# A change to a kernel

A Trainium2 kernel in raw Bass. Each change is traced through the code before it is run; then its result is given, and at the end why.

## The inputs

From the reference program:

~~~python
D_MODEL = 1024
BATCH = 1
SEQ = 1024
DEPTH = 2
DEC_BATCH = 1
DEC_SEQ = 32
PAST_LEN = 2048
CHUNK = 64
A_HEADS = 4
A_HEAD_DIM = 64
A_WIDTH = A_HEADS * A_HEAD_DIM
A_CHUNK = 128
B_HEADS = 8
B_KV_HEADS = 2
HEAD_DIM = 64
B_WIDTH = B_HEADS * HEAD_DIM
B_KV_WIDTH = B_KV_HEADS * HEAD_DIM
IDX_HEADS = 4
IDX_DIM = 64
TOPK_MAX = 256
Q_BLOCK = 128
ROPE_THETA = 10000.0
C_GROUPS = 4
C_WIDTH = 256
CONV_WIDTH = 31
MIX_WIDTH = A_WIDTH + B_WIDTH + C_WIDTH
D_FF = -(-(8 * D_MODEL) // (3 * 256)) * 256
N_MOD = 6
EPS = 1e-6
IN_SIZES = (2 * A_WIDTH, B_WIDTH, B_KV_WIDTH, B_KV_WIDTH, IDX_HEADS * IDX_DIM, IDX_DIM, IDX_HEADS, 2 * C_WIDTH)
N_IN = 2 * A_WIDTH + B_WIDTH + 2 * B_KV_WIDTH + IDX_HEADS * IDX_DIM + IDX_DIM + IDX_HEADS + 2 * C_WIDTH
kernel_name = 'hybrid_streaming_encoder_step'
_drawn_inputs = setup_inputs
def setup_inputs(seed: int = 0) -> dict:
    key = jax.random.key(seed)
    kk = jax.random.split(key, 26)
    nrm = lambda k, shape, s: jax.random.normal(k, shape, jnp.float32) * s
    return {
        'x_prompt': nrm(kk[0], (BATCH, SEQ, D_MODEL), 1.0),
        'x_sample': nrm(kk[1], (DEC_BATCH, DEC_SEQ, D_MODEL), 1.0),
        'cache_k': nrm(kk[2], (DEPTH, DEC_BATCH, PAST_LEN, B_KV_HEADS, HEAD_DIM), 1.0),
        'cache_v': nrm(kk[3], (DEPTH, DEC_BATCH, PAST_LEN, B_KV_HEADS, HEAD_DIM), 1.0),
        'cache_kidx': nrm(kk[4], (DEPTH, DEC_BATCH, PAST_LEN, IDX_DIM), 1.0),
        'state_conv': nrm(kk[5], (DEPTH, DEC_BATCH, CONV_WIDTH - 1, C_WIDTH), 0.5),
        'c_prompt': nrm(kk[6], (BATCH, D_MODEL), 1.0),
        'c_sample': nrm(kk[7], (DEC_BATCH, D_MODEL), 1.0),
        'w_ada': nrm(kk[8], (DEPTH, D_MODEL, N_MOD * D_MODEL), 0.5 * D_MODEL ** -0.5),
        'b_ada': nrm(kk[9], (DEPTH, N_MOD * D_MODEL), 0.01),
        'g_norm1': 1.0 + nrm(kk[10], (DEPTH, D_MODEL), 0.01),
        'g_norm2': 1.0 + nrm(kk[11], (DEPTH, D_MODEL), 0.01),
        'w_in': nrm(kk[12], (DEPTH, D_MODEL, N_IN), D_MODEL ** -0.5),
        'w_spatial': nrm(kk[13], (DEPTH, A_HEADS, A_CHUNK, A_CHUNK), A_CHUNK ** -0.5),
        'b_spatial': 1.0 + nrm(kk[14], (DEPTH, A_HEADS, A_CHUNK), 0.1),
        'w_dw': nrm(kk[15], (DEPTH, CONV_WIDTH, C_WIDTH), CONV_WIDTH ** -0.5),
        'b_dw': nrm(kk[16], (DEPTH, C_WIDTH), 0.01),
        'g_cnorm': 1.0 + nrm(kk[17], (DEPTH, C_WIDTH), 0.01),
        'w_out': nrm(kk[18], (DEPTH, MIX_WIDTH, D_MODEL), MIX_WIDTH ** -0.5),
        'w_gate': nrm(kk[19], (DEPTH, D_MODEL, D_FF), D_MODEL ** -0.5),
        'w_up': nrm(kk[20], (DEPTH, D_MODEL, D_FF), D_MODEL ** -0.5),
        'w_down': nrm(kk[21], (DEPTH, D_FF, D_MODEL), D_FF ** -0.5),
        'g_final': 1.0 + nrm(kk[22], (D_MODEL,), 0.01),
    }
def setup_inputs(seed=0):
    import zlib
    import numpy as np
    out = dict(_drawn_inputs(seed))
    spreads = {}
    factors = {'b_ada': 3.325,
     'g_norm1': 4.915,
     'g_norm2': 8.0,
     'b_spatial': 3.802,
     'b_dw': 8.0,
     'g_cnorm': 8.0,
     'g_final': 5.646}
    for name, (base, spread) in spreads.items():
        noise = np.random.default_rng([zlib.crc32(name.encode()), seed]).standard_normal(out[name].shape)
        drawn = base * np.exp(spread * noise) if base else spread * noise
        out[name] = __import__('jax').numpy.asarray(drawn.astype(out[name].dtype))
    for name, factor in factors.items():
        out[name] = (out[name] * factor).astype(out[name].dtype)
    return out
~~~

## The kernel

This version passes the check below. Parts that the changes do not touch are left out, as marked.

~~~python
from contextlib import ExitStack
import numpy as np
import concourse.bass as bass
from concourse import mybir
ALU = mybir.AluOpType
ACT = mybir.ActivationFunctionType
AX = mybir.AxisListType
F32 = mybir.dt.float32
F32R = mybir.dt.float32r
BF16 = mybir.dt.bfloat16
U32 = mybir.dt.uint32
P = 128
D = 1024
KD = D // P
SEQ, DEC, PAST = 1024, 32, 2048
TOK = SEQ + DEC
NT, TW = 3, TOK // 3
DEPTH = 2
HD = 64
QB = SEQ // P
FF = 22
GROUPS = (6, 5, 6, 5)
# ... lines 23 to 25 left out
CB = 32
# ... lines 27 to 34 left out
SC_AT = [sum(WIDTHS[:n]) for n in range(len(WIDTHS) + 1)]
# ... lines 36 to 54 left out
SAMPLE_CHUNKS = [(c, min(512, SAMPLE_KEYS - c)) for c in range(0, SAMPLE_KEYS, 512)]
# ... lines 56 to 60 left out
OUT_STRIPS = 8
ROTATED = [S_KIW, S_QI0, S_QI1, S_K, S_Q0, S_Q1, S_Q2, S_Q3]
COPIED = [S_CA0, S_CG0, S_CA1, S_CG1, S_AV0, S_AV1, S_AU0, S_AU1, S_V]
FIRST_OUT = IN_STRIPS
FIRST_FF = FIRST_OUT + OUT_STRIPS
STRIPS = FIRST_FF + 2 * FF + len(GROUPS) * KD
# ... lines 67 to 71 left out
LN_EXP = "natural_log_exp_and_others"
# ... lines 73 to 75 left out
C_ID, C_ONES, C_MEAN, C_WK, C_GF, C_NSD = 0, P, 2 * P, 3 * P, 3 * P + 4 * NSRCH, 3 * P + 4 * NSRCH + 8
C_COLS = C_NSD + P
TILE = TOK * 4
ADA_PE, ADA_DVE = 5, 7
ZB = 4352
class Signal:
    def __init__(self, sem, per_layer, first=0):
        self.sem, self.per_layer, self.first = sem, per_layer, first
    def at(self, l, n):
        assert not isinstance(n, int) or isinstance(l, int) or n + self.first > 0
        return l * self.per_layer + (n + self.first)
def build(nc, a, o):
    a, o = dict(a), dict(o)
    with ExitStack() as ctx:
        def signal(name, per_layer, first=0):
            return Signal(ctx.enter_context(nc.semaphore(name)), per_layer, first)
        base = nc.sbuf_base + (-nc.sbuf_base) % 64
        end = nc.sbuf_usable_end
        def place(name, off, shape, dt):
            size = int(np.prod(shape[1:])) * (2 if dt == BF16 else 4)
            assert base + off + size <= end, (name, base + off + size - end)
# ... lines 97 to 107 stand in the diff
        PT_O = W_O + (QB + 1) * 2 * P * 4
        vnat = place("vnat", PT_O, [P, QB + 1, P], F32)
        gv = place("gv", X_O, [P, 2, TOK], F32)
        gu = place("gu", X_O + 2 * TILE, [P, 2, TOK], F32)
        hp = place("hp", X_O + 4 * TILE, [P, 2, HPW], F32)
        cy = place("cy", X_O + 4 * TILE, [P, 2, TOK], F32)
        sg = place("sg", X_O + 4 * TILE + 2 * HPW * 4, [P, TOK], F32)
        wsp = place("wsp", X_O + 5 * TILE + 2 * HPW * 4, [P, 4, P], F32)
        assert X_O + 5 * TILE + 2 * HPW * 4 + 2048 <= H_O
        w_raw = place("w_raw", RING_O, [P, KD, P], F32)
        w_hi = [place(f"w_hi{s}", RING_O + 4096 * (1 + s), [P, KD, P], F32R) for s in range(2)]
        w_lo = [place(f"w_lo{s}", RING_O + 4096 * (3 + s), [P, KD, P], F32R) for s in range(2)]
        w_ada0 = [place(f"w_ada0_{s}", o, [P, 4, D], F32) for s, o in enumerate((H_O, H_O + 16384, R_O, R_O + 16384))]
        q = place("q", R_O, [P, 4, TOK], F32)
        k = place("k", R_O + 4 * TILE, [P, TOK], F32)
        vT = place("vT", R_O + 5 * TILE, [P, TOK], F32)
        hT = place("hT", R_O, [P, 2, HPB, CB], F32)
        CW_O = R_O + 2 * HPW * 4
        cw = [place(f"cw{s}", CW_O + s * 4096, [P, 8, P], F32) for s in range(CONV_SLOTS)]
        kic = place("kic", CW_O + 8192, [P, PAST], F32)
        assert CW_O + CONV_SLOTS * 4096 <= R_O + 6 * TILE
        qi = place("qi", R_O + 6 * TILE, [P, 2, TOK], F32)
        ki = place("ki", R_O + 8 * TILE, [P, TOK], F32)
        notsel = place("notsel", R_O + 6 * TILE, [P, SC_AT[-1]], BF16)
        SC_O = R_O + 9 * TILE
# ... lines 133 to 135 left out
        Z_O = SC_O + SC_AT[-1] * 4
        swapped = place("swapped", Z_O, [P, TOK], F32)
        wiT = place("wiT", Z_O + ZB, [P, TOK], F32)
        co = place("co", Z_O + ZB, [P, SEQ // CB + 1, CB], F32)
        st_tmp = place("st_tmp", Z_O + ZB, [P, TOK], F32)
        rank = place("rank", Z_O, [P, SEQ], F32)
        rank_samp = place("rank_samp", SC_O, [P, SAMPLE_KEYS], F32)
        CS_O = Z_O + 2 * ZB
        cossin = place("cossin", CS_O, [P, 2, TOK], F32)
        negmax = place("negmax", CS_O, [P, 8, P], F32R)
        recip = place("recip", CS_O + 4096, [64, 2, 512], F32)
        cond_row = place("cond_row", Z_O, [P, 2, D], F32)
        w_ada = [place(f"w_ada{s}", CS_O + s * 4096, [P, D], F32) for s in range(2)]
# ... lines 149 to 154 stand in the diff
        m_hi = place("m_hi", R_O, [P, KD, TOK], F32R)
# ... lines 156 to 162 stand in the diff
            t = place(name, at[0], shape, dt)
            at[0] += int(np.prod(shape[1:])) * (2 if dt == BF16 else 4)
            at[0] += -at[0] % 32
            return t
        vec = small("vec", [P, V_COLS], F32)
        con = small("con", [P, C_COLS], F32)
        q_samp = small("q_samp", [P, 4 * DEC], F32)
        qi_samp = small("qi_samp", [P, 2 * DEC], F32)
        ones_r = small("ones_r", [P, P], F32R)
        neg_ident = small("neg_ident", [P, 4, P], BF16)
        neg_fold = small("neg_fold", [DEC, 4, DEC], BF16)
        notsel_diag = small("notsel_diag", [P, P], BF16)
        fold = small("fold", [P, DEC], F32)
        wsel = small("wsel", [P, DEC], F32)
        wcol = small("wcol", [P, 1], F32)
        wi = small("wi", [P, QB + 1, 4], F32)
        cond_in = small("cond_in", [P, KD, 2], F32)
        cond = small("cond", [P, KD, 2], F32)
        mod_raw = small("mod_raw", [P, 2, 48], F32)
# ... lines 182 to 187 stand in the diff
        relu = probs
        s_sgn = small("s_sgn", [P, NSRCH], F32)
        s_rank = small("s_rank", [P, NSRCH], F32)
        s_need = small("s_need", [P, NSRCH], F32)
        s_thr = small("s_thr", [P, NSRCH], U32)
        s_cand = small("s_cand", [P, NSRCH], U32)
        s_cnt = small("s_cnt", [P, NSRCH], F32)
        s_keep = small("s_keep", [P, NSRCH], U32)
        s_bit = small("s_bit", [P, 1], U32)
        s_tmp = small("s_tmp", [P, NSRCH], F32)
        ps = ctx.enter_context(nc.psum_tensor("ps", [P, 8, 512], F32))
        ident = con[:, C_ID:C_ID + P]
        ones = con[:, C_ONES:C_ONES + P]
        mean_w = con[:, C_MEAN:C_MEAN + P]
        def tiles3(bank):
            return ps[:, bank:bank + NT, 0:TW]
        def as3(ap):
            return ap.rearrange("p (a b) -> p a b", a=NT)
        def stat_parts(s):
            if s == ST_SAMPLED:
                return [(src[:, :, SEQ:TOK], st_tmp[:, at:at + 2 * DEC].rearrange("p (a b) -> p a b", a=2),
                         ps[:, 6, at:at + 2 * DEC].rearrange("p (a b) -> p a b", a=2)) for src, at in ((gv, 0), (cy, 2 * DEC))]
            src = gv[:, s - ST_GATE, 0:SEQ] if s < ST_SAMPLED else cy[:, s - ST_CONV, 0:SEQ]
            return [(src.rearrange("p (a b) -> p a b", a=2), st_tmp[:, 0:SEQ].rearrange("p (a b) -> p a b", a=2), ps[:, 6:8, :])]
# ... lines 212 to 223 left out
        row_loaded = signal("row_loaded", DMA, DMA)
# ... lines 225 to 227 left out
        mod_ready = signal("mod_ready", 1)
        sq_ready = signal("sq_ready", 2 * KD, KD)
        sq_taken = signal("sq_taken", 2 * KD, KD)
# ... lines 231 to 237 stand in the diff
        w_hi_ready = signal("w_hi_ready", STRIPS)
        w_ready = signal("w_ready", STRIPS, 1)
        w_used = signal("w_used", STRIPS, 2)
# ... lines 241 to 296 left out
        ss_ready = signal("ss_ready", N_SL)
        ss_taken = signal("ss_taken", N_SL)
        c_ready = signal("c_ready", 2)
# ... lines 300 to 307 stand in the diff
        carried = signal("carried", 0)
        y_stored = [signal(f"y_stored{s}", 0) for s in range(2)]
        block = ctx.enter_context(nc.Block())
        G_STRIP = [FIRST_FF + 2 * sum(GROUPS[:g]) + g * KD for g in range(len(GROUPS))]
        G_BLOCK = [sum(GROUPS[:g]) for g in range(len(GROUPS))]
        G_ADA = [2 * sum(GROUPS[:g]) + g for g in range(len(GROUPS))]
        assert G_ADA[-1] + 2 * GROUPS[-1] + 1 == 48
        DOTS = [(n, i, c, min(512, (i + 1) * P - c), hp) for n, i in enumerate(SEARCHED)
# ... lines 316 to 318 left out
        def settle(eng):
            eng.sem_inc(carried.sem, 1)
# ... lines 321 to 323 left out
        def _(sp):
# ... lines 325 to 334 left out
            for l in range(DEPTH):
                def load_strip(j, src, nk=KD):
                    sp.wait_ge(w_ready.sem, w_ready.at(l, j))
                    settle(sp)
                    sp.dma_start(w_raw[:, 0:nk, :], src).then_inc(w_loaded.sem, 16)
                def load_ada(m, slot):
                    sp.wait_ge(ada_used.sem, ada_used.at(l, m - 1))
                    settle(sp)
                    sp.dma_start(w_ada[slot][:], a["w_ada"][l, m]).then_inc(ada_loaded[slot].sem, 16)
                load_strip(0, a["w_in"][l, 0])
                sp.wait_ge(x_fed.sem, x_fed.at(l, 0))
# ... lines 346 to 355 left out
                for j in range(IN_STRIPS):
                    if j:
                        load_strip(j, a["w_in"][l, j])
                    if j == S_QI1:
                        sp.wait_ge(h_ready.sem, h_ready.at(l, KD))
# ... lines 361 to 378 left out
                    if j == 9:
                        sp.wait_ge(hp_ready.sem, hp_ready.at(l, 2))
                        settle(sp)
                        sp.dma_start(o["cp"][l], hp[:, :, HP0 + SEQ - CW + 1:HP0 + SEQ]).then_inc(conv_stored.sem, 16)
# ... lines 383 to 395 left out
                    if j == S_Q3:
                        sp.wait_ge(st_done.sem, st_done.at(l, ST_SAMPLED + 1))
                        settle(sp)
                        sp.dma_start(o["av"][l], gv[:, :, SEQ:TOK]).then_inc(av_stored.sem, 16)
# ... lines 400 to 414 left out
                for j in range(1, OUT_STRIPS):
                    load_strip(FIRST_OUT + j, a["w_out"][l, j])
                    if j == 1:
                        sp.wait_ge(c_ready.sem, c_ready.at(l, 2))
                        settle(sp)
                        for d in range(4, KD):
                            bring_back(d)
                for e in range(2):
                    load_strip(FIRST_FF + e, a["w_up"][l, 0, e])
                sp.wait_ge(w_used.sem, w_used.at(l, FIRST_FF))
                sp.dma_start(cond_row[:], a["cond_row"]).then_inc(row_loaded.sem, 16)
                for g, nf in enumerate(GROUPS):
                    if g:
                        for e in range(2):
                            load_strip(G_STRIP[g] + e, a["w_up"][l, G_BLOCK[g], e])
                    with sp.Fori(1, nf) as f:
                        for e in range(2):
                            load_strip(f * 2 + (G_STRIP[g] + e), a["w_up"][l, f + G_BLOCK[g], e])
                        for e in range(2):
                            load_ada(f * 2 + (G_ADA[g] + e - 2), (G_ADA[g] + e) % 2)
                    for d in range(2):
                        load_strip(G_STRIP[g] + 2 * nf + d, a["w_down"][l, d, :, G_BLOCK[g]:G_BLOCK[g] + nf], nf)
                    for e in range(2):
                        load_ada(G_ADA[g] + 2 * nf - 2 + e, (G_ADA[g] + e) % 2)
                    with sp.Fori(2, KD) as d:
                        load_strip(d + (G_STRIP[g] + 2 * nf), a["w_down"][l, d, :, G_BLOCK[g]:G_BLOCK[g] + nf], nf)
                    load_ada(G_ADA[g] + 2 * nf, G_ADA[g] % 2)
            for i in range(KD):
                sp.wait_ge(h_hi_ready.sem, h_hi_ready.at(DEPTH, i + 1))
# ... lines 444 to 446 left out
            for done in (ki_stored, kv_stored, av_stored, conv_stored):
                sp.wait_ge(done.sem, done.at(DEPTH, 0))
        @block.gpsimd
        def _(pool):
            for l in range(DEPTH):
                def split_lo(j, slot):
                    pool.wait_ge(w_hi_ready.sem, w_hi_ready.at(l, j + 1))
                    nc.gpsimd.tensor_tensor(w_lo[slot][:], w_raw[:], w_hi[slot][:].bitcast(F32), ALU.subtract)\
                        .then_inc(w_ready.sem, 1)
                def rotate(n):
# ... lines 457 to 460 left out
                    nc.gpsimd.tensor_tensor(swapped[0:rows, :], swapped[0:rows, :], cossin[0:rows, 1, :], ALU.mult).then_inc(z_sin.sem, 1)
                    pool.wait_ge(z_sin.sem, z_sin.at(l, n + 1))
                    nc.gpsimd.tensor_tensor(dst, dst, swapped[0:rows, :], ALU.add).then_inc((idx_rot if n < 3 else kv_rot).sem, 1)
                split_lo(0, 0)
                split_lo(1, 1)
                pool.wait_ge(h_ready.sem, h_ready.at(l, KD))
# ... lines 467 to 469 left out
                nc.gpsimd.memset(hp[:, :, HP0 + SEQ:HPS - CW + 1], 0.0).then_inc(hp_edges.sem, 1)
                for j in range(2, IN_STRIPS):
# ... lines 472 to 479 left out
                    if j - 2 in (S_CG0, S_CG1):
                        m = (S_CG0, S_CG1).index(j - 2)
                        pool.wait_ge(z_act.sem, z_act.at(l, COPIED.index(j - 2) + 1))
                        for dst, t0, n in ((HP0, 0, SEQ), (HPS, SEQ, DEC)):
                            last = nc.gpsimd.tensor_tensor(hp[:, m, dst:dst + n], hp[:, m, dst:dst + n], sg[:, t0:t0 + n], ALU.mult)
# ... lines 485 to 488 left out
                pool.wait_ge(w_used.sem, w_used.at(l, IN_STRIPS))
                nc.gpsimd.memset(vaug[:, :, :, HD:P], 1.0).then_inc(vaug_ones.sem, 1)
                split_lo(FIRST_OUT + 1, 1)
                with pool.Fori(0, (STRIPS - FIRST_OUT - 2) // 2) as n:
                    for e in range(2):
                        split_lo(n * 2 + (FIRST_OUT + 2 + e), e)
        @block.scalar
        def _(act):
            def power(dst, src, exponent, bias, scale, view=lambda v: v):
# ... lines 498 to 514 stand in the diff
                        nc.scalar.mul(hf[kk % 2][:], xn[kk % 2][:], con[:, C_GF + kk:C_GF + kk + 1])\
# ... lines 516 to 527 stand in the diff
                act.wait_ge(w_loaded.sem, w_loaded.at(l, (j + 1) * 16))
                if isinstance(j, int) and j == FIRST_OUT:
                    act.wait_ge(w_used.sem, w_used.at(l, j))
                else:
                    act.wait_ge(w_used.sem, w_used.at(l, j - 1))
                nc.scalar.copy(w_hi[slot][:], w_raw[:]).then_inc(w_hi_ready.sem, 1)
            def square_fed(l, kk, n, e):
                act.wait_ge(x_fed.sem, x_fed.at(l, n))
                act.wait_ge(sq_taken.sem, sq_taken.at(l, kk + (KD - 1)))
                square(kk, e)
            act.wait_ge(const_loaded.sem, 32)
            nc.scalar.activation(cond[:], cond_in[:], ACT.Silu).then_inc(cond_ready.sem, 1)
            for n in range(ADA_PE):
# ... lines 541 to 544 left out
                if n == 1:
                    act.wait_ge(consts_made.sem, 1)
                    act.wait_ge(x_loaded.sem, 16)
                    for kk in range(KD):
                        if kk >= 2:
                            act.wait_ge(sq_taken.sem, kk - 1)
                        square(kk, kk % 2)
                    act.wait_ge(row_loaded.sem, 16)
# ... lines 553 to 559 stand in the diff
                    act.wait_ge(dots_ready.sem, dots_ready.at(l, n + 1))
                    if 2 <= n < N_DOTS + 2:
                        act.wait_ge(relu_taken.sem, relu_taken.at(l, n - 1))
                    nc.scalar.activation(relu[n % 2][:, 0:heads, 0:w], ps[:, 6:6 + heads, 0:w], ACT.Relu).then_inc(relu_ready.sem, 1)
                def count(step, scores):
                    act.wait_ge(cand_ready.sem, cand_ready.at(l, step + 1))
                    for n in scores:
                        rows = P if n < PSRCH else DEC
                        last = nc.scalar.activation(notsel[0:rows, SC_AT[n]:SC_AT[n + 1]],
                                                    score[0:rows, SC_AT[n]:SC_AT[n + 1]], ACT.Sign, scale=-1.0,
                                                    bias=s_cand[0:rows, n:n + 1].bitcast(F32),
                                                    accum_out=s_cnt[0:rows, n:n + 1])
                    last.then_inc(counted.sem, 1)
                def square_centred(s):
# ... lines 574 to 576 left out
                    for src, tmp, _ in stat_parts(s):
                        last = nc.scalar.activation(tmp, src, ACT.Square)
# ... lines 579 to 588 left out
                for j in range(IN_STRIPS):
                    bank = strip_bank(j)
                    if j == S_KIW:
                        act.wait_ge(w_used.sem, w_used.at(l, j + 1))
                        nc.scalar.copy(as3(wiT[64:68, :]), ps[64:68, bank:bank + NT, 0:TW]).then_inc(wi_rows.sem, 1)
                    if j in COPIED:
                        act.wait_ge(w_used.sem, w_used.at(l, j + 1))
                        if j in (S_CA0, S_CA1):
# ... lines 597 to 601 left out
                            nc.scalar.copy(hp[:, m, HPS:HPW], ps[:, bank + 2, SEQ - 2 * TW:TW]).then_inc(z_act.sem, 1)
                        elif j in (S_CG0, S_CG1):
                            if j == S_CG1:
                                act.wait_ge(hp_ready.sem, hp_ready.at(l, 1))
                            nc.scalar.activation(as3(sg[:]), tiles3(bank), ACT.Sigmoid).then_inc(z_act.sem, 1)
                        elif j == S_V:
                            nc.scalar.copy(as3(vT[:]), tiles3(bank)).then_inc(z_act.sem, 1)
                        else:
                            dst = {S_AV0: gv[:, 0, :], S_AV1: gv[:, 1, :], S_AU0: gu[:, 0, :], S_AU1: gu[:, 1, :]}[j]
                            nc.scalar.activation(as3(dst), tiles3(bank), ACT.Gelu).then_inc(z_act.sem, 1)
# ... lines 612 to 631 left out
                for m in range(2):
# ... lines 633 to 636 left out
                    nc.scalar.copy(vnat[0:DEC, QB, :], ps[0:DEC, 5, 0:P]).then_inc(vn_ready.sem, 1)
# ... lines 638 to 668 left out
                for t, (c, w) in enumerate(SAMPLE_CHUNKS):
# ... lines 670 to 675 left out
                for kk in range(KD):
                    if kk == KD - 4:
                        for m in range(2):
                            act.wait_ge(st_done.sem, st_done.at(l, ST_CONV + m + 1))
                            nc.scalar.activation(mix[:, 6 + m, :], cy[:, m, :], ACT.Silu,
                                                 scale=vec[:, V_GCN + m:V_GCN + m + 1]).then_inc(c_ready.sem, 1)
                    if kk == KD - 2:
                        act.drain()
                    nc.scalar.copy(m_hi[:, kk, :], mix[:, kk, :]).then_inc(m_hi_ready.sem, 1)
                with act.Fori(0, KD // 2) as d:
                    for e in range(2):
# ... lines 687 to 702 stand in the diff
                        nc.scalar.copy(a_hi[:, f, :], act_f[:]).then_inc(a_hi_ready.sem, 1)
                        split_hi(l, j + 3, 1)
                    last_group = g == len(GROUPS) - 1
                    with act.Fori(0, KD // 2 - (1 if last_group else 0)) as d:
                        for e in range(2):
                            split_hi(l, d * 2 + (G_STRIP[g] + 2 * nf + 2 + e), e)
                            if last_group:
                                square_fed(l, d * 2 + e, d * 2 + (KD * g + e + 1), e)
# ... lines 711 to 717 stand in the diff
                pe.wait_ge(sumsq_ready.sem, sumsq_ready.at(l, which + 1))
                for t in range(NT):
# ... lines 720 to 734 stand in the diff
                    if beside is not None:
                        beside(kk)
            pe.wait_ge(const_loaded.sem, 32)
# ... lines 738 to 746 left out
            for l in range(DEPTH):
                rms(l, 0)
# ... lines 749 to 812 left out
                for j in range(IN_STRIPS):
# ... lines 814 to 824 left out
                    def beside(kk):
# ... lines 826 to 852 left out
                for m in range(2):
# ... lines 854 to 860 left out
                    nc.tensor.transpose(ps[0:DEC, 5, 0:P], gv[:, m, SEQ:TOK], ident).then_inc(vn_turned.sem, 1)
# ... lines 862 to 871 left out
                nc.tensor.transpose(ps[0:DEC, 5, 0:P], vT[:, SEQ:TOK], ident).then_inc(v_turned.sem, 1)
# ... lines 873 to 882 left out
                def pair_free(unit):
                    if unit in IN_PLACE_BEFORE:
                        kind, n = IN_PLACE_BEFORE[unit]
                        taken = s_taken if kind == "L" else p_ready
                        pe.wait_ge(taken.sem, taken.at(l, n + 1))
# ... lines 888 to 952 left out
                def sst(t):
                    c0, w = SAMPLE_CHUNKS[t]
# ... lines 955 to 978 left out
                def spv(t):
                    c0, w = SAMPLE_CHUNKS[t]
# ... lines 981 to 984 left out
                    for kb in range(w // rows):
                        for n in range(2):
                            vals = vcache[:, c0 // P + kb, n, :] if c0 < PAST else vaug[0:DEC, QB, n, :]
                            last = nc.tensor.matmul(ps[:, 3 + n, 0:P], vals, probs[(N_S + t) % 2][0:rows, n, kb * P:(kb + 1) * P],
                                                    start=(c0 + kb == 0), stop=(c0 >= PAST))
# ... lines 990 to 996 left out
                for j in range(2):
                    strip(l, FIRST_OUT + j, j, 3 * j, KD, m_hi, m_lo, (m_ready, 0) if j == 0 else None)
                with pe.Fori(1, KD // 2) as d:
# ... lines 1000 to 1013 stand in the diff
                            strip(l, d * 2 + (G_STRIP[g] + 2 * nf + e), e, 3 * e, nf, a_hi, a_lo,
                                  (a_ready, G_BLOCK[g]) if e == 0 else None)
# ... lines 1016 to 1039 stand in the diff
                    last = nc.vector.scalar_tensor_tensor(out=junk[:] if c == 0 else w, in0=w, scalar=1.0,
                                                          in1=cond_row[:, c, :], op0=ALU.mult, op1=ALU.mult,
                                                          accum_out=mod_raw[:, c, bass.ds(m, 1)])
                return last
            def next_layer(l, f, c):
                slot = c % 2
                dve.wait_ge(ada_loaded[slot].sem, ada_loaded[slot].at(l, (f + (c // 2 + 1)) * 16))
                modulate(w_ada[slot][:], f * 2 + c).then_inc(ada_used.sem, 1)
                dve.drain()
            def modulation(l):
                dve.wait_ge(vec_loaded.sem, vec_loaded.at(l, 16))
                b_ada = vec[:, V_BADA:V_BADA + 48].rearrange("p (s k) -> p s k", s=6)
                for c in range(2):
                    nc.vector.tensor_tensor(mod[:, :, :, c], mod_raw[:, c, :].rearrange("p (s k) -> p s k", s=6), b_ada,
                                            ALU.add)
                dve.drain()
                for which, g0 in enumerate((V_G1, V_G2)):
                    for c in range(2):
                        last = nc.vector.scalar_tensor_tensor(out=gain[:, which, :, c], in0=mod[:, 3 * which + 1, :, c],
# ... lines 1059 to 1065 stand in the diff
            nc.vector.memset(s_cnt[:], 0.0)
            nc.vector.memset(w_raw[:], 0.0)
            nc.vector.tensor_copy(ones_r[:], ones)
            for b in range(4):
                nc.vector.tensor_scalar(neg_ident[:, b, :], ident, -BIG, None, ALU.mult)
                nc.vector.tensor_scalar(neg_fold[:, b, :], ident[0:DEC, 0:DEC], -BIG, None, ALU.mult)
                nc.vector.tensor_copy(fold[DEC * b:DEC * (b + 1), :], ident[DEC * b:DEC * (b + 1), DEC * b:DEC * (b + 1)])
            nc.vector.tensor_copy(notsel_diag[:], con[:, C_NSD:C_NSD + P])
            dve.drain()
            dve.sem_inc(consts_made.sem, 1)
            dve.wait_ge(x_loaded.sem, 16)
            nc.vector.memset(sumsq[:], 0.0)
            dve.drain()
            for kk in range(KD):
                add_square(kk + 1, kk % 2)
# ... lines 1081 to 1090 left out
            nc.vector.tensor_copy(mod_raw[:, :, 0:4 * ADA_PE],
                                  ps[:, 7, 0:8 * ADA_PE].rearrange("p (m c) -> p c m", c=2)).then_inc(ada_used.sem, 2)
            dve.drain()
# ... lines 1094 to 1100 stand in the diff
                    if before is not None:
                        dve.wait_ge(before[0].sem, before[0].at(l, before[1]))
                    nc.vector.stream_shuffle(as3(swapped[0:rows, :]), z, swap_pairs).then_inc(z_rot.sem, 1)
                def count(out_col, n, scalar, compare):
                    rows = P if n < NSRCH - 1 else DEC
                    nc.vector.tensor_scalar(notsel[0:rows, SC_AT[n]:SC_AT[n + 1]], score[0:rows, SC_AT[n]:SC_AT[n + 1]],
                                            scalar, None, compare, ALU.add, accum_out=out_col[0:rows, n:n + 1])
                def start_search(n0, n1):
# ... lines 1109 to 1113 left out
                    nc.vector.tensor_scalar(s_sgn[:, n0:n1], s_tmp[:, n0:n1], 2.0, -1.0, ALU.mult, ALU.add)
                    for need, c in ((s_rank, C_WK), (s_need, C_WK + 2 * NSRCH)):
                        nc.vector.tensor_tensor(need[:, n0:n1], s_tmp[:, n0:n1], con[:, c + n0:c + n1], ALU.mult)
                    dve.drain()
                    for need, c in ((s_rank, C_WK + NSRCH), (s_need, C_WK + 3 * NSRCH)):
                        nc.vector.tensor_tensor(need[:, n0:n1], need[:, n0:n1], con[:, c + n0:c + n1], ALU.add)
# ... lines 1120 to 1192 left out
                def scale(s):
# ... lines 1194 to 1201 left out
                def take_conv(group):
# ... lines 1203 to 1205 left out
                    bias = vec[:, V_BDW + CB * m + c:V_BDW + CB * m + c + 8].unsqueeze(2)
# ... lines 1207 to 1209 left out
                    nc.vector.tensor_tensor(co[:, n:n + 1, c:c + 8].rearrange("p b c -> p c b"), made[:, :, n + 1:n + 2],
                                            bias, ALU.add).then_inc(conv_taken.sem, 1)
# ... lines 1212 to 1220 left out
                for j in range(IN_STRIPS):
                    bank = strip_bank(j)
                    if j in ROTATED:
                        dve.drain()
                        dve.wait_ge(w_used.sem, w_used.at(l, j + 1))
# ... lines 1226 to 1233 left out
                    if j == S_QI1:
# ... lines 1235 to 1243 left out
                        nc.vector.tensor_scalar(wsel[:], fold[:], wcol[:, 0:1], None, ALU.mult).then_inc(wi_ready.sem, 1)
# ... lines 1245 to 1266 left out
                    if j + 1 == SAMPLE_IN:
                        for c, (c0, w) in enumerate(samp_chunks):
                            dve.wait_ge(samp_sum.sem, samp_sum.at(l, c + 1))
                            s0 = SC_AT[NSRCH - 1] + c0
                            nc.vector.tensor_copy(score[0:DEC, s0:s0 + w], ps[0:DEC, 7, 0:w]).then_inc(samp_taken.sem, 1)
# ... lines 1272 to 1293 left out
                for m in range(2):
                    dve.wait_ge(sp_ready.sem, sp_ready.at(l, m + 1))
                    for e in range(2):
                        r = slice(64 * e, 64 * e + 64)
                        bias = vec[r, V_BS + P * m:V_BS + P * (m + 1)]
# ... lines 1299 to 1305 left out
                    nc.vector.tensor_tensor(mix[:, m, :], mix[:, m, :], gu[:, m, :], ALU.mult).then_inc(gated.sem, 1)
# ... lines 1307 to 1380 left out
                output(QB, 3, DEC, SEQ, TOK)
                for kk in range(KD):
                    dve.wait_ge(m_hi_ready.sem, m_hi_ready.at(l, kk + 1))
                    nc.vector.tensor_tensor(m_lo[:, kk, :], mix[:, kk, :], m_hi[:, kk, :].bitcast(F32), ALU.subtract)\
                        .then_inc(m_ready.sem, 1)
                def add_gated(which, d, bank, done):
                    for c, dst, src in (
                            (0, x[:, d, 0:2 * TW].rearrange("p (a b) -> p a b", a=2), ps[:, bank:bank + 2, 0:TW]),
                            (0, x[:, d, 2 * TW:SEQ], ps[:, bank + 2, 0:SEQ - 2 * TW]),
                            (1, x[:, d, SEQ:TOK], ps[:, bank + 2, SEQ - 2 * TW:TW])):
                        last = nc.vector.scalar_tensor_tensor(out=dst, in0=src, scalar=mod[:, which, d, c:c + 1],
                                                              in1=dst, op0=ALU.mult, op1=ALU.add)
                    last.then_inc(done.sem, 1)
# ... lines 1394 to 1412 stand in the diff
                        dve.drain()
                        if g == 0:
                            dve.wait_ge(row_ready.sem, row_ready.at(l, 1))
                        for e in range(2):
                            next_layer(l, f, G_ADA[g] + e)
                    if g == len(GROUPS) - 1:
                        nc.vector.memset(sumsq[:], 0.0)
                        dve.drain()
                    with dve.Fori(0, KD // 2) as d:
                        for e in range(2):
                            dve.wait_ge(w_used.sem, w_used.at(l, d * 2 + (G_STRIP[g] + 2 * nf + e + 1)))
                            add_gated(5, d * 2 + e, 3 * e, x_fed)
# ... lines 1425 to 1431 stand in the diff
def _rotary():
    half = HD // 2
    inv = np.power(np.float64(10000.0), (np.float32(-2.0) * np.arange(half, dtype=np.float32) / np.float32(HD))
                   .astype(np.float64)).astype(np.float32)
    pos = np.concatenate([np.arange(SEQ), PAST + np.arange(DEC)]).astype(np.float32)
# ... lines 1437 to 1519 left out
    kk = got["k"].reshape(DEPTH, 2, HD, TOK)[:, :, back].transpose(0, 3, 1, 2)
# ... lines 1521 to 1527 left out
~~~

## The check

Each version is built for the chip and then run in the instruction-level simulator with its race detector on. The run must end, and the outputs must be finite and agree with the reference within bounds. A version can fail by a data race, a semaphore race, a deadlock, NaN or inf, wrong values, a read of memory that it has not written, or a refusal by the build. The simulator fills memory that was never written with NaN and refuses most reads of bytes that still belong to an earlier tile.

## Change 1, to the kernel above

~~~diff
--- before.py
+++ after.py
@@ -97,11 +97,13 @@
             return nc.alloc_sbuf_tensor_at(name, shape, dt, offset=base + off)
         X_O = 0
         H_O = X_O + KD * TILE
-        RING_O = H_O + 2 * KD * TILE
+        RING_O = H_O + 2 * KD * (TILE + 8)
         R_O = RING_O + 5 * 4096
         x = place("x", X_O, [P, KD, TOK], F32)
         h_hi = place("h_hi", H_O, [P, KD, TOK], F32R)
         h_lo = place("h_lo", H_O + KD * TILE, [P, KD, TOK], F32R)
+        u_hi = place("u_hi", H_O, [P, KD, TOK + 2], F32R)
+        u_lo = place("u_lo", H_O + KD * (TILE + 8), [P, KD, TOK + 2], F32R)
         mix = place("mix", H_O, [P, KD, TOK], F32)
         W_O = H_O + KD * TILE
         vaug = place("vaug", W_O, [P, QB + 1, 2, P], F32)
@@ -149,6 +151,8 @@
         junk = place("junk", Z_O - 4 * D, [P, D], F32)
         sq = [place(f"sq{s}", H_O + (KD + 5 + s) * TILE, [P, TOK], F32) for s in range(2)]
         sumsq = place("sumsq", H_O + (KD + 7) * TILE, [P, TOK], F32)
+        sq2 = [place("sq2_0", Z_O + ZB, [P, TOK], F32), place("sq2_1", CS_O, [P, TOK], F32)]
+        sumsq2 = place("sumsq2", CS_O + TILE, [P, TOK], F32)
         rstd = place("rstd", R_O + 3 * TILE, [P, TOK], F32)
         xn = [place(f"xn{s}", R_O + (4 + s) * TILE, [P, TOK], F32) for s in range(2)]
         hf = [place(f"hf{s}", R_O + (6 + s) * TILE, [P, TOK], F32) for s in range(2)]
@@ -156,7 +160,7 @@
         m_lo = place("m_lo", R_O + KD * TILE, [P, KD, TOK], F32R)
         a_hi = place("a_hi", R_O, [P, GROUPS[0], TOK], F32R)
         a_lo = place("a_lo", R_O + GROUPS[0] * TILE, [P, GROUPS[0], TOK], F32R)
-        silu = place("silu", R_O + 2 * GROUPS[0] * TILE, [P, TOK], F32)
+        gate_f = place("gate_f", R_O + 2 * GROUPS[0] * TILE, [P, TOK], F32)
         act_f = place("act_f", R_O + (2 * GROUPS[0] + 1) * TILE, [P, TOK], F32)
         at = [CS_O + 2 * TILE]
         def small(name, shape, dt):
@@ -182,6 +186,9 @@
         mod = small("mod", [P, 6, KD, 2], F32)
         gain = small("gain", [P, 2, KD, 2], F32)
         eps = small("eps", [P, 1], F32)
+        gate_b = small("gate_b", [P, 2], F32)
+        up_b = small("up_b", [P, 2], F32)
+        rstd2 = small("rstd2", [P, TOK], F32)
         smax2 = small("smax2", [P, 2, 2, 8], F32)
         smax_s = small("smax_s", [P, 2, N_SL + 1], F32)
         probs = [small(f"probs{s}", [P, 2, 512], F32) for s in range(2)]
@@ -231,7 +238,7 @@
         sumsq_ready = signal("sumsq_ready", 2)
         rms_summed = signal("rms_summed", 2)
         rstd_ready = signal("rstd_ready", 2)
-        xn_ready = signal("xn_ready", 2 * KD)
+        xn_ready = signal("xn_ready", KD)
         h_hi_ready = signal("h_hi_ready", 2 * KD)
         h_ready = signal("h_ready", 2 * KD)
         w_loaded = signal("w_loaded", STRIPS * DMA)
@@ -300,8 +307,10 @@
         m_hi_ready = signal("m_hi_ready", KD)
         m_ready = signal("m_ready", KD)
         x_mixed = signal("x_mixed", KD)
-        silu_ready = signal("silu_ready", FF, 1)
-        act_ready = signal("act_ready", FF, 1)
+        gate_scaled = signal("gate_scaled", FF, 1)
+        up_scaled = signal("up_scaled", FF, 1)
+        silu_ready = signal("silu_ready", FF)
+        act_ready = signal("act_ready", FF)
         a_hi_ready = signal("a_hi_ready", FF)
         a_ready = signal("a_ready", FF)
         x_fed = signal("x_fed", len(GROUPS) * KD, 1)
@@ -498,17 +507,16 @@
                 nc.scalar.activation(view(dst), src, ACT.Ln, bias=bias, scale=scale)
                 act.drain()
                 return nc.scalar.activation(dst, dst, ACT.Exp, scale=exponent)
-            def square(kk, e):
-                nc.scalar.activation(sq[e][:], x[:, kk, :], ACT.Square).then_inc(sq_ready.sem, 1)
-            def norm(l, which, final=False):
-                c0 = KD * which
-                if which == 0 and not final:
+            def square(kk, e, into=sq):
+                nc.scalar.activation(into[e][:], x[:, kk, :], ACT.Square).then_inc(sq_ready.sem, 1)
+            def norm(l, final=False):
+                if not final:
                     split_hi(l, 0, 0)
                 nc.scalar.preload_act_table_set(LN_EXP)
-                act.wait_ge(rms_summed.sem, rms_summed.at(l, which + 1))
+                act.wait_ge(rms_summed.sem, rms_summed.at(l, 1))
                 power(rstd[:], tiles3(3), -0.5, eps[:, 0:1], 1.0 / D, as3).then_inc(rstd_ready.sem, 1)
                 for kk in range(KD):
-                    act.wait_ge(xn_ready.sem, xn_ready.at(l, c0 + kk + 1))
+                    act.wait_ge(xn_ready.sem, xn_ready.at(l, kk + 1))
                     if final:
                         if kk >= 2:
                             act.wait_ge(y_stored[kk % 2].sem, 16 * (kk // 2))
@@ -516,12 +524,12 @@
                             .then_inc(h_hi_ready.sem, 1)
                         continue
                     if kk >= 2:
-                        act.wait_ge(h_ready.sem, h_ready.at(l, c0 + kk - 1))
-                    if kk == 0 and which == 0:
+                        act.wait_ge(h_ready.sem, h_ready.at(l, kk - 1))
+                    if kk == 0:
                         act.wait_ge(mod_ready.sem, mod_ready.at(l, 1))
                     for c, (t0, t1) in enumerate(((0, SEQ), (SEQ, TOK))):
                         nc.scalar.activation(hf[kk % 2][:, t0:t1], xn[kk % 2][:, t0:t1], ACT.Identity,
-                                             bias=mod[:, 3 * which, kk, c:c + 1], scale=gain[:, which, kk, c:c + 1])
+                                             bias=mod[:, 0, kk, c:c + 1], scale=gain[:, 0, kk, c:c + 1])
                     act.drain()
                     nc.scalar.copy(h_hi[:, kk, :], hf[kk % 2][:]).then_inc(h_hi_ready.sem, 1)
             def split_hi(l, j, slot):
@@ -553,7 +561,7 @@
                     nc.scalar.activation(cond_row[:], cond_row[:], ACT.Silu).then_inc(row_ready.sem, 1)
             for l in range(DEPTH):
                 act.wait_ge(x_fed.sem, x_fed.at(l, 0))
-                norm(l, 0)
+                norm(l)
                 split_hi(l, 1, 1)
                 n_dots = 0
                 def relu_step(n, heads, w):
@@ -687,16 +695,27 @@
                         split_hi(l, d * 2 + (FIRST_OUT + 2 + e), e)
                         act.wait_ge(x_mixed.sem, x_mixed.at(l, d * 2 + (e + 1)))
                         act.wait_ge(sq_taken.sem, sq_taken.at(l, d * 2 + (e - 1)))
-                        square(d * 2 + e, e)
-                norm(l, 1)
+                        square(d * 2 + e, e, sq2)
+                        for c, (t0, t1) in enumerate(((0, SEQ), (SEQ, TOK))):
+                            last = nc.scalar.activation(u_hi[:, d * 2 + e, t0:t1], x[:, d * 2 + e, t0:t1], ACT.Copy,
+                                                        scale=gain[:, 1, d * 2 + e, c:c + 1])
+                        last.then_inc(h_hi_ready.sem, 1)
+                nc.scalar.preload_act_table_set(LN_EXP)
+                act.wait_ge(rms_summed.sem, rms_summed.at(l, 2))
+                nc.scalar.activation(rstd2[:, SEQ:TOK], ps[:, 5, 0:DEC], ACT.Ln, bias=eps[:, 0:1], scale=1.0 / D)
+                nc.scalar.activation(rstd2[:, 0:SEQ].rearrange("p (a b) -> p a b", a=2), ps[:, 6:8, :], ACT.Ln,
+                                     bias=eps[:, 0:1], scale=1.0 / D)
+                act.drain()
+                nc.scalar.activation(rstd2[:], rstd2[:], ACT.Exp, scale=-0.5).then_inc(rstd_ready.sem, 1)
                 act.wait_ge(row_loaded.sem, row_loaded.at(l, 16))
                 nc.scalar.activation(cond_row[:], cond_row[:], ACT.Silu).then_inc(row_ready.sem, 1)
                 for g, nf in enumerate(GROUPS):
                     with act.Fori(0, nf) as f:
                         j = f * 2 + G_STRIP[g]
-                        act.wait_ge(w_used.sem, w_used.at(l, j + 1))
-                        act.wait_ge(act_ready.sem, act_ready.at(l, f + G_BLOCK[g]))
-                        nc.scalar.activation(as3(silu[:]), tiles3(0), ACT.Silu).then_inc(silu_ready.sem, 1)
+                        act.wait_ge(gate_scaled.sem, gate_scaled.at(l, f + (G_BLOCK[g] + 1)))
+                        for c, (t0, t1) in enumerate(((0, SEQ), (SEQ, TOK))):
+                            last = nc.scalar.activation(gate_f[:, t0:t1], gate_f[:, t0:t1], ACT.Silu, bias=gate_b[:, c:c + 1])
+                        last.then_inc(silu_ready.sem, 1)
                         split_hi(l, j + 2, 0)
                         act.wait_ge(act_ready.sem, act_ready.at(l, f + (G_BLOCK[g] + 1)))
                         act.wait_ge(x_fed.sem, x_fed.at(l, KD * g))
@@ -711,7 +730,7 @@
                 for e in range(2):
                     square_fed(l, KD - 2 + e, KD * (len(GROUPS) - 1) + KD - 1 + e, e)
             act.wait_ge(x_fed.sem, x_fed.at(DEPTH, 0))
-            norm(DEPTH, 0, final=True)
+            norm(DEPTH, final=True)
         @block.tensor
         def _(pe):
             def rms(l, which):
@@ -720,15 +739,16 @@
                     last = nc.tensor.matmul(ps[:, 3 + t, 0:TW], ones, sumsq[:, t * TW:(t + 1) * TW],
                                             start=True, stop=True)
                 last.then_inc(rms_summed.sem, 1)
-            def strip(l, j, slot, bank, nk, hi, lo, k_ready=None, beside=None):
+            def strip(l, j, slot, bank, nk, hi, lo, k_ready=None, beside=None, more=0):
                 pe.wait_ge(w_ready.sem, w_ready.at(l, j + 1))
                 for kk in range(nk):
                     if k_ready is not None:
                         pe.wait_ge(k_ready[0].sem, k_ready[0].at(l, k_ready[1] + kk + 1))
                     for p, (wt, mv) in enumerate(((w_hi, hi), (w_hi, lo), (w_lo, hi))):
                         for t in range(NT):
-                            last = nc.tensor.matmul(ps[:, bank + t, 0:TW], wt[slot][:, kk, :],
-                                                    mv[:, kk, t * TW:(t + 1) * TW],
+                            w = TW + more if t == NT - 1 else TW
+                            last = nc.tensor.matmul(ps[:, bank + t, 0:w], wt[slot][:, kk, :],
+                                                    mv[:, kk, t * TW:t * TW + w],
                                                     start=(kk == 0 and p == 0), stop=(kk == nk - 1 and p == 2))
                     if kk == nk - 1:
                         last.then_inc(w_used.sem, 1)
@@ -1000,14 +1020,22 @@
                     for e in range(2):
                         pe.wait_ge(x_mixed.sem, x_mixed.at(l, d * 2 + (e - 1)))
                         strip(l, d * 2 + (FIRST_OUT + e), e, 3 * e, KD, m_hi, m_lo)
-                rms(l, 1)
+                def rms2(kk):
+                    if kk == KD - 2:
+                        pe.wait_ge(sumsq_ready.sem, sumsq_ready.at(l, 2))
+                        for bank, t0, t1 in ((5, SEQ, TOK), (6, 0, SEQ // 2), (7, SEQ // 2, SEQ)):
+                            last = nc.tensor.matmul(ps[:, bank, 0:t1 - t0], ones, sumsq2[:, t0:t1], start=True, stop=True)
+                        last.then_inc(rms_summed.sem, 1)
+                pe.wait_ge(x_mixed.sem, x_mixed.at(l, KD - 1))
+                strip(l, FIRST_FF, 0, 0, KD, u_hi, u_lo, (h_ready, KD), rms2, 2)
+                pe.wait_ge(rstd_ready.sem, rstd_ready.at(l, 2))
+                strip(l, FIRST_FF + 1, 1, 3, KD, u_hi, u_lo, None, None, 2)
                 for g, nf in enumerate(GROUPS):
-                    with pe.Fori(0, nf) as f:
-                        for e, taken in enumerate((silu_ready, act_ready)):
+                    with pe.Fori(1 if g == 0 else 0, nf) as f:
+                        for e, taken in enumerate((gate_scaled, up_scaled)):
                             pe.wait_ge(x_fed.sem, x_fed.at(l, KD * g))
                             pe.wait_ge(taken.sem, taken.at(l, f + G_BLOCK[g]))
-                            strip(l, f * 2 + (G_STRIP[g] + e), e, 3 * e, KD, h_hi, h_lo,
-                                  (h_ready, KD) if (g, e) == (0, 0) else None)
+                            strip(l, f * 2 + (G_STRIP[g] + e), e, 3 * e, KD, u_hi, u_lo, None, None, 2)
                     with pe.Fori(0, KD // 2) as d:
                         for e in range(2):
                             pe.wait_ge(x_fed.sem, x_fed.at(l, d * 2 + (KD * g + e - 1)))
@@ -1016,24 +1044,23 @@
             rms(DEPTH, 0)
         @block.vector
         def _(dve):
-            def norm(l, which, final=False):
-                c0 = KD * which
+            def norm(l, final=False):
                 dve.sem_inc(sumsq_ready.sem, 1)
-                if which == 0 and not final:
+                if not final:
                     modulation(l)
-                dve.wait_ge(rstd_ready.sem, rstd_ready.at(l, which + 1))
+                dve.wait_ge(rstd_ready.sem, rstd_ready.at(l, 1))
                 for kk in range(KD + 1):
                     if kk < KD:
                         if kk >= 2:
-                            dve.wait_ge(h_hi_ready.sem, h_hi_ready.at(l, c0 + kk - 1))
+                            dve.wait_ge(h_hi_ready.sem, h_hi_ready.at(l, kk - 1))
                         nc.vector.tensor_tensor(xn[kk % 2][:], x[:, kk, :], rstd[:], ALU.mult).then_inc(xn_ready.sem, 1)
                     if kk >= 1 and not final:
-                        dve.wait_ge(h_hi_ready.sem, h_hi_ready.at(l, c0 + kk))
+                        dve.wait_ge(h_hi_ready.sem, h_hi_ready.at(l, kk))
                         nc.vector.tensor_tensor(h_lo[:, kk - 1, :], hf[(kk - 1) % 2][:], h_hi[:, kk - 1, :].bitcast(F32),
                                                 ALU.subtract).then_inc(h_ready.sem, 1)
-            def add_square(value, e):
+            def add_square(value, e, total=sumsq, of=sq):
                 dve.wait_ge(sq_ready.sem, value)
-                nc.vector.tensor_tensor(sumsq[:], sumsq[:], sq[e][:], ALU.add).then_inc(sq_taken.sem, 1)
+                nc.vector.tensor_tensor(total[:], total[:], of[e][:], ALU.add).then_inc(sq_taken.sem, 1)
                 dve.drain()
             def modulate(w, m):
                 for c in range(2):
@@ -1059,7 +1086,7 @@
                                                               scalar=1.0, in1=vec[:, g0:g0 + KD], op0=ALU.add, op1=ALU.mult)
                 last.then_inc(mod_ready.sem, 1)
             dve.wait_ge(const_loaded.sem, 32)
-            for passed in (x_fed, w_ready, w_used, w_used, silu_ready, act_ready):
+            for passed in (x_fed, w_ready, w_used, w_used, gate_scaled, up_scaled):
                 dve.sem_inc(passed.sem, 1)
             nc.vector.memset(eps[:], EPS)
             nc.vector.memset(score[:], 0.0)
@@ -1094,7 +1121,7 @@
             cos = cossin[:, 0, :]
             swap_pairs = [i ^ 1 for i in range(32)]
             for l in range(DEPTH):
-                norm(l, 0)
+                norm(l)
                 def rotate(bank, rows, dst, before):
                     z = ps[0:rows, bank:bank + NT, 0:TW]
                     nc.vector.tensor_tensor(as3(dst), z, as3(cos[0:rows, :]), ALU.mult)
@@ -1394,19 +1421,38 @@
                 for half in x_back:
                     dve.wait_ge(half.sem, half.at(l, 4 * 16))
                 settle(dve)
-                nc.vector.memset(sumsq[:], 0.0)
                 dve.drain()
+                nc.vector.tensor_copy(u_hi[:, :, TOK:TOK + 2], mod[:, 3, :, :])
+                nc.vector.memset(sumsq2[:], 0.0)
+                dve.drain()
+                nc.vector.tensor_tensor(u_lo[:, :, TOK:TOK + 2], mod[:, 3, :, :], u_hi[:, :, TOK:TOK + 2].bitcast(F32), ALU.subtract)
                 with dve.Fori(0, KD // 2) as d:
                     for e in range(2):
                         dve.wait_ge(w_used.sem, w_used.at(l, d * 2 + (FIRST_OUT + e + 1)))
                         add_gated(2, d * 2 + e, 3 * e, x_mixed)
-                        add_square(sq_ready.at(l, d * 2 + (e + 1)), e)
-                norm(l, 1)
+                        add_square(sq_ready.at(l, d * 2 + (e + 1)), e, sumsq2, sq2)
+                        dve.wait_ge(h_hi_ready.sem, h_hi_ready.at(l, d * 2 + (KD + e + 1)))
+                        for c, (t0, t1) in enumerate(((0, SEQ), (SEQ, TOK))):
+                            last = nc.vector.scalar_tensor_tensor(
+                                out=u_lo[:, d * 2 + e, t0:t1], in0=x[:, d * 2 + e, t0:t1], scalar=gain[:, 1, d * 2 + e, c:c + 1],
+                                in1=u_hi[:, d * 2 + e, t0:t1].bitcast(F32), op0=ALU.mult, op1=ALU.subtract)
+                        last.then_inc(h_ready.sem, 1)
+                dve.sem_inc(sumsq_ready.sem, 1)
+                dve.wait_ge(rstd_ready.sem, rstd_ready.at(l, 2))
                 for g, nf in enumerate(GROUPS):
                     with dve.Fori(0, nf) as f:
+                        dve.wait_ge(w_used.sem, w_used.at(l, f * 2 + (G_STRIP[g] + 1)))
+                        nc.vector.tensor_copy(gate_b[:], ps[:, 2, TW:TW + 2])
+                        nc.vector.tensor_tensor(as3(gate_f[:]), as3(rstd2[:]), tiles3(0), ALU.mult).then_inc(gate_scaled.sem, 1)
                         dve.wait_ge(w_used.sem, w_used.at(l, f * 2 + (G_STRIP[g] + 2)))
+                        nc.vector.tensor_copy(up_b[:], ps[:, 5, TW:TW + 2])
+                        nc.vector.tensor_tensor(as3(act_f[:]), as3(rstd2[:]), tiles3(3), ALU.mult).then_inc(up_scaled.sem, 1)
+                        dve.drain()
                         dve.wait_ge(silu_ready.sem, silu_ready.at(l, f + (G_BLOCK[g] + 1)))
-                        nc.vector.tensor_tensor(as3(act_f[:]), as3(silu[:]), tiles3(3), ALU.mult).then_inc(act_ready.sem, 1)
+                        for c, (t0, t1) in enumerate(((0, SEQ), (SEQ, TOK))):
+                            last = nc.vector.scalar_tensor_tensor(out=act_f[:, t0:t1], in0=act_f[:, t0:t1], scalar=up_b[:, c:c + 1],
+                                                                  in1=gate_f[:, t0:t1], op0=ALU.add, op1=ALU.mult)
+                        last.then_inc(act_ready.sem, 1)
                         dve.wait_ge(a_hi_ready.sem, a_hi_ready.at(l, f + (G_BLOCK[g] + 1)))
                         nc.vector.tensor_tensor(a_lo[:, f, :], act_f[:], a_hi[:, f, :].bitcast(F32), ALU.subtract)\
                             .then_inc(a_ready.sem, 1)
@@ -1425,7 +1471,7 @@
                             if g == len(GROUPS) - 1:
                                 add_square(sq_ready.at(l, d * 2 + (KD + e + 1)), e)
                     next_layer(l, nf, G_ADA[g])
-            norm(DEPTH, 0, final=True)
+            norm(DEPTH, final=True)
 def _tokens(prompt, sample):
     both = np.concatenate([np.asarray(prompt)[0], np.asarray(sample)[0]], 0)
     return np.ascontiguousarray(both.T.reshape(-1, P, TOK).transpose(1, 0, 2))
~~~

### Trace

1. Hunks in order.
 - Layout: RING_O moves up 2·8·8 = 128 bytes; `u_hi`, `u_lo` of width TOK+2 go at H_O.
 - `sq2` at Z_O+ZB and CS_O; `sumsq2` at CS_O+TILE.
 - `silu` becomes `gate_f`, same address.
 - New smalls `gate_b`, `up_b`, `rstd2`.
 - Signals: `xn_ready` now KD per layer; `gate_scaled`, `up_scaled` with first=1; `silu_ready`, `act_ready` lose first.
 - ACT: `norm` serves the first norm only; the out loop squares into `sq2` and writes `u_hi`; `rstd2` comes from banks 5 to 7; Silu works in place on `gate_f`.
 - PE: `strip` gains `more`; `rms2` runs inside strip FIRST_FF; the group 0 loop starts at 1.
 - DVE: shift columns, `u_lo`, scaling out of PSUM, bias and product.

2. Does the algebra hold? u = x·gain, and the two extra moving columns hold mod slot 3 for c=0,1. So W·u·rstd + W·shift equals W·(x·rstd·gain + shift). `gate_b` is ps[:,2,352:354]; the last tile t=2 has w=354 and reads columns 704 to 1058, the width of `u_hi`. 354 fp32 fit in a bank. The result agrees.

3. Are the gate counts right? `gate_scaled` starts at 1. For f=0 in group 0 there is no wait. For f=1, `gate_scaled.at(l,1)` = 22l+2, reached after DVE's first trip. For f=0 of group 1, at(l,6) = 22l+7, after six trips. ACT waits at(l,f+1), the current trip. `silu_ready.at(l,f+1)` and `act_ready.at(l,f+1)` now count from zero with no preset; the preset list was changed accordingly. The counts fit.

4. `sq_ready`, `sq_taken`, `h_hi_ready`, `h_ready`: per layer, 8 squares in the out loop and 8 in the last group, matching 2·KD. `h_hi_ready` gets 8 from `norm` and 8 from `u_hi`; DVE waits at(l, d·2+KD+e+1), i.e. 9 to 16. `xn_ready` drops to 8. No count disagrees.

5. Can the out loop block? For d=0,e=0 ACT splits, waits x_mixed 1, writes sq2_0 and u_hi[0]; DVE does `add_gated`, then `add_square`, then u_lo[0]. PE strip FIRST_FF waits x_mixed KD-1 = 7 (bank 0 freed by strip 6) and h_ready 9 to 16. `rms2` at kk=6 waits sumsq_ready 2, sent by DVE after its whole loop. DVE does not need strip FIRST_FF by then. ACT reaches rms_summed after its loop. No cycle appears.

6. Banks: `rms2` writes 5, 6, 7 while strip FIRST_FF writes 0 to 2. Bank 5 held strip 7, drained before sumsq_ready. Strip FIRST_FF+1 into 3 to 5 waits rstd_ready 2, after ACT read bank 5. Bank order is therefore semaphore-held.

7. Do `u_hi`/`u_lo` hit live data? They cover `mix`, whose DVE readers precede in a drained queue and whose ACT readers are covered by m_hi_ready 8. `vaug` and the regions behind it were consumed before `output(QB, ...)`; some of those lines are left out. The old `sq`, `sumsq` (H_O+13·TILE up) are inside `u_lo`, but are next touched in the last group: `sumsq` by memset after the f loop, whose final a step follows strips that read u. The shift columns become visible to PE through a later h_ready after a drain, and for u_lo through later same-queue DVE instructions whose drain in `add_square` precedes it.

8. `gate_f` and `act_f` lie at R_O+12·TILE and +13·TILE, in `m_lo`. DVE writes them only after strip FIRST_FF, which follows the out strips on PE. Across trips, `gate_f` is rewritten after DVE's own product, and `act_f` after a_hi_ready. The product reads `up_b` after `dve.drain()`. These accesses are ordered.

9. `sq2` and `sumsq2` addresses. `sumsq2` runs from CS_O+4224 to CS_O+8448, under `w_ada1` (CS_O+4096 to 8192); sq2_1 at CS_O to 4224 is under `w_ada0`. The first `load_ada` follows `load_strip(FIRST_FF+3)`, which needs strip FIRST_FF+2 split, which ACT does after silu of f=0, hence after rms_summed. Those two are protected.

10. And sq2_0? It occupies Z_O+4352 to Z_O+8576. `cond_row = place("cond_row", Z_O, [P, 2, D], F32)` covers Z_O to Z_O+8192. The overlap is 3840 bytes per partition. The old `sq` sat at H_O and had no overlap with it. So the question is who orders the `cond_row` DMA after the last use of sq2_0.

11. SP issues it after `load_strip(FIRST_FF+1)` and `sp.wait_ge(w_used.sem, w_used.at(l, FIRST_FF))`. By the convention "w_used.at(l, j+1) is strip j finished", this means PE finished out strip 7. The last use of sq2_0 is kk=6 (d=3,e=0): ACT square, then DVE `add_square`.

12. Does strip 7 depend on square 6? PE waits `x_mixed.at(l, d * 2 + (e - 1))` with d=3,e=1: x_mixed 6, meaning add_gated of strip 5. DVE's order is add_gated(5), add_square(5), u_lo(5), then strip 6. Square 4 is thus taken beforehand, square 6 is not. Strip 7's weights were split by ACT at d=2,e=1, earlier still.

13. Does the other SP wait help? `load_strip(FIRST_FF+1)` waits w_ready for strip FIRST_FF. ACT issues `split_hi(l, d*2+(FIRST_OUT+2+e), e)` for it at d=3,e=0, immediately before the x_mixed wait and `square(6, 0, sq2)`. So that signal precedes the square instead of following it. `settle` increments `carried` and, as printed, waits on nothing.

14. So after strip 6, two independent chains run: PE strip 7 to w_used to the DMA write of `cond_row`; and DVE add_gated(6) to ACT write of sq2_0 to DVE read in `add_square`. No semaphore joins them. The 72 matmuls of strip 7 usually leave time, but duration is no order. The Trainium skill's page on the big picture calls unsynchronized concurrent access to the same memory a real hazard.

15. Legality: the new DVE ops read at most one PSUM tensor each (`rstd2` is SBUF), as the skill's PSUM page asks, and PSUM reads start at fp32 addresses. Growth in smalls is about 4.3 KiB; the total cannot be formed because column constants are left out.

16. Weighing: values, counts and banks look right. The unordered `cond_row` DMA against square 6 in sq2_0 occurs in layer 0 on any schedule, since no edge exists. A happens-before detector should report it even where timing is kind. A space refusal stays a lesser possibility. The forecast is a data race on Z_O+4352 to Z_O+8192.

Verdict before the run: it fails with a data race (chance of passing: 12 in 100).

### Result

The version failed with a data race.

~~~text
RaceCondition: Single-core race (core 0)
WRITE(cond_row_96) without proper synchronization with prior op READ(sq2_0_103) which is DVE instruction #796, but this WRITE is only synchronized with DVE instructions through #789. The current op is SDMA packets on HWDGE queue of SP (qSPDynamicHW) engines 0,1,2,3,4,5,6,7,8,9,10,11,12,13,14,15 (#79 on engine 0).
Prior Instruction I-13338 : DVE TensorTensor wait:S[sq_ready]>=R[DVE_tmp_13335] out=[dt.float32@sumsq2_105_set:[[1056, 128], [1, 1056]]] in=[dt.float32@sumsq2_105_set:[[1056, 128], [1, 1056]], dt.float32@sq2_0_103_set:[[1056, 128], [1, 1056]]] op=AluOpType.add  update:S[sq_taken]++1
Current Instruction I-331 :  SP DMACopy wait:S[w_used]>=27 out=[dt.float32@cond_row_96_set:[[2048, 128], [1, 2048]]] in=[dt.float32@in_cond_row_set:[[2048, 128], [1, 2048]]] queue=qSPDynamicHW mode=Copy oob_is_err=True cce_op=AluOpType.bypass single_packet=False ant_dge_precooked=True  update:S[row_loaded]+=16
~~~

## Trying a fix

Steps 10 to 14 found it: the WRITE of `cond_row` is SP's DMA with `S[w_used]>=27`, the prior READ DVE's #796 on `sq2_0`, likely square 6, beyond #789. SP must wait for `sq_taken` to count squares 0 to 6; `sq2_1` lies clear of `cond_row`.

~~~diff
--- before.py
+++ after.py
@@ -432,4 +432,6 @@
                     load_strip(FIRST_FF + e, a["w_up"][l, 0, e])
                 sp.wait_ge(w_used.sem, w_used.at(l, FIRST_FF))
+                sp.wait_ge(sq_taken.sem, sq_taken.at(l, KD - 1))
+                settle(sp)
                 sp.dma_start(cond_row[:], a["cond_row"]).then_inc(row_loaded.sem, 16)
                 for g, nf in enumerate(GROUPS):
~~~

`sq_taken.at(l, KD - 1)` is 15 in layer 0 and 31 in layer 1, reached by the `add_square` of square 6; that read follows ACT's write through `sq_ready`. Later increments come from DVE in order. Square 6 needs no load that SP issues after this wait, so no cycle forms. `settle(sp)` follows the printed pattern. The main risk is a second fault that the race hid, in reused regions whose lines are left out, or in values. Chance of passing: 80 in 100.

The patched version passed the check.

The pass confirms that one more wait removes the reported race; the patched version was not run on a chip. `S[w_used]>=27` is the wait of layer 0, and strip 7's own wait already covers the reads of squares 0, 2 and 4 in `sq2_0`, so the reported READ is square 6's. It cures the fault: the DMA now follows the last read of `sq2_0`, and the `sq2` placement stays. Given up is the freedom of the DMA to run beside square 6 and its sum. As printed, `settle(sp)` only increments `carried`; no run tested whether the wait needs it. The printed lines show no second place to mend.

## Why change 1 failed

The rule, from the code and the message: an overwrite by a DMA or by another engine must be ordered after the last read of the bytes, and a wait on one chain does not cover a parallel one.

Before the change, `sq` lay at `H_O + (KD + 5 + s) * TILE`, away from `cond_row`, so the wait for strip 7 did not have to cover the squares.

A chip has no such edge either. Wrong data there is possible; not run.

The trace in hindsight. Steps 10 to 14 decided it and hold: the 3840-byte overlap, then the finding that strip 7 waits, among DVE's signals, only for x_mixed 6. Recounted, strip 7 has 8·3·3 = 72 matmuls, and the w_ready wait in step 13 covers strips through FIRST_FF, split just before square 6.

Two details are off. Step 1 says that `norm` serves the first norm only, but it still serves the final one through `norm(DEPTH, final=True)`. Step 15 puts the growth in smalls at about 4.3 KiB, but with padding it is 32 + 32 + 4224 = 4288 bytes, about 4.2 KiB; the 128 bytes by which `RING_O` moves bring the total to 4416.

The first run shows that the `settle` calls in the earlier strip loads gave no order here. Step 7 rested partly on left-out lines about `vaug` and the regions behind it, and step 15 could not form the space total; the kernel built, which closes the space doubt. The patched version passed, so the check found no second fault behind the race.

To carry over. When scratch moves into an address shared with a DMA destination, trace the DMA's wait back to the last reader of the new tenant. A wait that proves a later matmul strip finished need not cover a parallel Vector and Scalar chain.
